# A change to a kernel

A Trainium2 kernel in raw Bass. Each change is traced through the code before it is run; then its result is given, and at the end why.

## The inputs

From the reference program:

~~~python
D_MODEL = 1024
BATCH = 1
SEQ = 512
DEPTH = 1
DEC_BATCH = 8
DEC_SEQ = 4
PAST_LEN = 4096
PAGE_SIZE = 128
S5_WIDTH = D_MODEL // 2
S5_GROUP = 16
S5_GROUPS = S5_WIDTH // S5_GROUP
S5_STATE = 64
RET_HEADS = 4
RET_DK = D_MODEL // 8
RET_DV = D_MODEL // 8
RET_WIDTH = RET_HEADS * RET_DV
RET_CHUNK = 128
MIX_WIDTH = S5_WIDTH + RET_WIDTH
IN_WIDTH = S5_WIDTH + RET_HEADS * (2 * RET_DK + 2 * RET_DV)
IN_SPLITS = (S5_WIDTH,
             S5_WIDTH + RET_HEADS * RET_DK,
             S5_WIDTH + 2 * RET_HEADS * RET_DK,
             S5_WIDTH + 2 * RET_HEADS * RET_DK + RET_WIDTH)
D_FF = ((8 * D_MODEL // 3 + 255) // 256) * 256
N_MOD = 9
ROPE_BASE = 10000.0
EPS = 1e-6
kernel_name = 'hymba_s5_retnet_macaron_adaln_step'
~~~

The reference program's inputs, by name, type and shape:

~~~text
x_prompt: float32 [1, 512, 1024]
x_sample: float32 [8, 4, 1024]
state_ssm_re: float32 [1, 8, 32, 64]
state_ssm_im: float32 [1, 8, 32, 64]
state_ret: float32 [1, 8, 4, 128, 128]
c_prompt: float32 [1, 1024]
c_sample: float32 [8, 1024]
w_ada: float32 [1, 1024, 9216]
b_ada: float32 [1, 9216]
norm_ffn1: float32 [1, 1024]
ffn1_w_in: float32 [1, 1024, 5632]
ffn1_w_out: float32 [1, 2816, 1024]
norm_mix: float32 [1, 1024]
w_in_mix: float32 [1, 1024, 2560]
s5_lambda_re: float32 [1, 32, 64]
s5_lambda_im: float32 [1, 32, 64]
s5_log_dt: float32 [1, 32]
s5_b_re: float32 [1, 32, 64, 16]
s5_b_im: float32 [1, 32, 64, 16]
s5_c_re: float32 [1, 32, 16, 64]
s5_c_im: float32 [1, 32, 16, 64]
s5_d: float32 [1, 512]
s5_w_glu: float32 [1, 512, 1024]
w_out_mix: float32 [1, 1024, 1024]
norm_ffn2: float32 [1, 1024]
ffn2_w_in: float32 [1, 1024, 5632]
ffn2_w_out: float32 [1, 2816, 1024]
w_ada_final: float32 [1024, 2048]
b_ada_final: float32 [2048]
norm_final: float32 [1024]
~~~

## The kernel

This version passes the check below. Parts that the changes do not touch are left out, as marked.

~~~python
from contextlib import ExitStack, contextmanager
import numpy as np
import concourse.bass as bass
from concourse import mybir
F32, F32R = mybir.dt.float32, mybir.dt.float32r
ALU, ACT = mybir.AluOpType, mybir.ActivationFunctionType
P = 128
D_MODEL, SEQ, DEC_BATCH, DEC_SEQ, PAST_LEN = 1024, 512, 8, 4, 4096
D_FF = ((8 * D_MODEL // 3 + 255) // 256) * 256
EPS = 1e-6
DT = D_MODEL // P
HALVES = 2
HP, HS = SEQ // 2, DEC_BATCH * DEC_SEQ // 2
HALF = HP + HS
NS = DEC_BATCH * DEC_SEQ
TOK = SEQ + NS
NC_ = 1 + DEC_BATCH
FT = D_FF // P
HT = FT // 2
KMAX = HT
HEADS, DK, DV = 4, P, P
CT, NT, SEG = 4, 16, 128
ADA_BLOCKS, ADA_UNITS, ADA_N = 22, 4, 512
MOD_TILES = ADA_BLOCKS * 4
SH1, SC1, G1, SH2, SC2, G2, SH3, SC3, G3, SHF, SCF = range(0, MOD_TILES, DT)
UP = [(0, HT, DT), (15, HT, DT), (48, HT, DT), (63, HT, DT)]
DOWN = [(11, 4, HT), (26, 4, HT), (59, 4, HT), (74, 4, HT)]
PROJ_U, PROJ_REST, GLU, OUT = (30, 2, DT), (32, 8, DT), (40, 4, 4), (44, 4, DT)
PHASES = [UP[0], DOWN[0], UP[1], DOWN[1], PROJ_U, PROJ_REST, GLU, OUT, UP[2], DOWN[2], UP[3], DOWN[3]]
PAIRS = 78
def k_tiles(pair):
    return next(k for first, n, k in PHASES if first <= pair < first + n)
_two = np.float64(2 * np.pi)
_p0 = 6.28125
# ... lines 35 to 43 stand in the diff
PRM_N = _at
HC = {"mask": (0, SEQ), "qmask": (SEQ, SEQ + DEC_BATCH * NS)}
HC_N = SEQ + DEC_BATCH * NS
HS_C = {}
_at = 0
for _name, _n in (("kdec", 5), ("g4", 1), ("smask", NS), ("bmask", DEC_BATCH)):
    HS_C[_name] = (_at, _at + _n)
    _at += _n
HS_N = _at
class Steps:
    def __init__(self, eng, sem):
        self.eng, self.sem, self.base, self.k = eng, sem, 0, 0
    def mark(self, ins):
        ins.then_inc(self.sem, 1)
        self.k += 1
    def wait(self):
        self.eng.wait_ge(self.sem, self.base + self.k)
    def step(self, ins):
        self.mark(ins)
        self.wait()
    @contextmanager
    def loop(self, start, end, per):
        before = self.base + self.k
# ... lines 67 to 71 left out
def build(nc, a):
    with ExitStack() as ctx:
        def sb(name, shape, dt=F32):
            return ctx.enter_context(nc.sbuf_tensor(name, shape, dt))
        sems = {}
        def sem(name):
            if name not in sems:
                sems[name] = ctx.enter_context(nc.semaphore(name))
            return sems[name]
        x = sb("x", [P, DT, HALVES, HALF])
        h_hi = sb("h_hi", [P, DT, HALVES, HALF], F32R)
        h_lo = sb("h_lo", [P, DT, HALVES, HALF], F32R)
        w_raw = [sb(f"w_raw{s}", [P, KMAX, P]) for s in range(2)]
        w_hi = [sb(f"w_hi{s}", [P, KMAX, P], F32R) for s in range(2)]
        w_lo = [sb(f"w_lo{s}", [P, KMAX, P], F32R) for s in range(2)]
        mod = sb("mod", [P, MOD_TILES, NC_])
        prm = sb("prm", [P, PRM_N])
        c_split = sb("c_split", [P, DT, 2 * NC_], F32R)
        lb = sb("lb", [P, CT, 2, P])
        lc = sb("lc", [P, NT, 2, 32])
        sumsq, root = (sb(n, [P, HALVES, HALF]) for n in ("sumsq", "root"))
        rms = sb("rms", [P, 6])
# ... lines 94 to 100 stand in the diff
        mv = sb("mv", [P, 5, 2])
        hrstd = sb("hrstd", [P, 5, 1])
        eps_t = sb("eps_t", [P, 1])
        epsm = sb("epsm", [P, 5, 2])
        x_last = sb("x_last", [P, 2, NT])
        carry = sb("carry", [P, 2, 4])
        ct4 = sb("ct4", [P, 4, 4])
        g = nc.sbuf_tensor("hid_hi", [P, HT, HALVES, HALF], F32R)
        hid_hi = g.__enter__()
        g2 = nc.sbuf_tensor("hid_lo", [P, HT, HALVES, HALF], F32R)
        hid_lo = g2.__enter__()
        glu_hi, glu_lo = hid_hi[:, 4:4 + CT], hid_lo[:, 0:CT]
        g2.__exit__(None, None, None)
        g.__exit__(None, None, None)
        proj = sb("proj", [P, 20, TOK])
        bus = sb("bus", [P, 2, NT, NS])
        norm_tmp, norm_out = (proj[:, n:n + DT].rearrange("p t (h c) -> p t h c", h=HALVES) for n in (DT, 0))
        sb("hid_rest", [P, 2 * HT * TOK - 20 * TOK - 2 * NT * NS])
        with ExitStack() as e_life:
            et = e_life.enter_context(nc.sbuf_tensor("et", [P, 2, NT, SEG], F32))
        with ExitStack() as late:
            def lsb(name, shape):
                return late.enter_context(nc.sbuf_tensor(name, shape, F32))
# ... lines 124 to 127 left out
        sb("et_region", [P, 2 * NT * SEG])
        with ExitStack() as life:
            ada_raw = [life.enter_context(nc.sbuf_tensor(f"ada_raw{u}", [P, 2, ADA_N], F32)) for u in range(ADA_UNITS)]
            ada_hi = [life.enter_context(nc.sbuf_tensor(f"ada_hi{u}", [P, 2, ADA_N], F32R)) for u in range(2)]
            ada_lo = [life.enter_context(nc.sbuf_tensor(f"ada_lo{u}", [P, 2, ADA_N], F32R)) for u in range(2)]
        with ExitStack() as life:
            def rsb(name, shape):
                return life.enter_context(nc.sbuf_tensor(name, shape, F32))
# ... lines 136 to 141 left out
        with ExitStack() as life:
            def rsb(name, shape):
                return life.enter_context(nc.sbuf_tensor(name, shape, F32))
# ... lines 145 to 153 left out
            xs_last = rsb("xs_last", [P, 2, NT, DEC_BATCH])
        sb("ada_region", [P, 2 * ADA_UNITS * 2 * ADA_N])
        def raw_of(b, u):
            if isinstance(b, int) and b in (1, 2):
# ... lines 158 to 164 stand in the diff
        pn = ctx.enter_context(nc.psum_tensor("pn", [P, 2, 512], F32))
        pa = ctx.enter_context(nc.psum_tensor("pa", [P, 512], F32))
        pt = ctx.enter_context(nc.psum_tensor("pt", [P, 512], F32))
        def prmv(name):
            return prm[:, PRM[name][0]:PRM[name][1]]
# ... lines 170 to 175 left out
        def sample(t):
            return t[:, :, HP:HALF]
# ... lines 178 to 185 left out
        def view(t, n):
            return flat(t)[:, 0:n]
# ... lines 188 to 195 left out
        ada_early = [[sem(f"ada_early{b}_{u}") for u in range(ADA_UNITS)] for b in (1, 2)]
        def ada_arrival(b, u):
            if isinstance(b, int) and b in (1, 2):
                return ada_early[b - 1][u], 16
# ... lines 200 to 205 stand in the diff
        sumsq_ready, ms_ready, root_ready = sem("sumsq_ready"), sem("ms_ready"), sem("root_ready")
        squares = sem("squares")
        scale1_ready = sem("scale1_ready")
        diag_ready, rstd_ready = sem("diag_ready"), sem("rstd_ready")
# ... lines 210 to 240 left out
        def _(sp):
# ... lines 242 to 297 left out
            for r in range(2):
                sp.dma_start(flat(tmp[r])[:, 0:NT * 32], a["s5_b"][r]).then_inc(b_in, 16)
# ... lines 300 to 316 left out
            sp.wait_ge(x_last_ready, 2 * CT)
# ... lines 318 to 351 left out
        def _(pool):
            st = Steps(pool, pool_step)
            def tt(out, in0, in1, op, moving=False):
                if moving:
                    pool.sem_inc(pool_settled, 1)
                return pool.tensor_tensor(out, in0, in1, op)
            def split_lo(pair, s, k):
                pool.wait_ge(hi_ready[s], pair + 1)
                tt(w_lo[s][:, 0:k], w_raw[s][:, 0:k], w_hi[s][:, 0:k].bitcast(F32), ALU.subtract).then_inc(lo_ready[s], 1)
# ... lines 361 to 387 left out
            def segment(ct, j):
# ... lines 389 to 396 left out
                tt(xc[b][:, 1], pa_, pb_, ALU.add).then_inc(xi_ready, 1)
            def rotate(m, swapped, ct, rotated):
# ... lines 399 to 402 left out
                tt(tile, tile, swap[:], ALU.add, moving=True).then_inc(rotated, 1)
            def channel_tile(ct, k_next):
# ... lines 405 to 416 left out
                pool.tensor_copy(x_last[:, 1, bass.ds(4 * ct, 4)], xc[1][:, 1, :, SEG - 1]).then_inc(x_last_ready, 1)
# ... lines 418 to 433 left out
            def head(h, split_g=False, last=False):
# ... lines 435 to 440 left out
                tt(h_lo[:, h + 4], tmp[1][:], h_hi[:, h + 4].bitcast(F32), ALU.subtract, moving=True).then_inc(r_lo_ready, 1)
                if split_g:
                    for m in (2 * h, 2 * h + 1):
                        pool.wait_ge(g_hi_ready, m + 1)
                        for n, part in ((HP, prompt), (HS, sample)):
                            at = 0 if part is prompt else SEQ
                            ins = tt(part(h_lo[:, m]), proj[:, m, at:at + 2 * n].rearrange("p (h n) -> p h n", h=2),
                                     part(h_hi[:, m]).bitcast(F32), ALU.subtract, moving=True)
# ... lines 449 to 456 left out
            normed_phase(2, UP[2])
            split_pairs(DOWN[2])
            split_pairs(UP[3])
            split_pairs(DOWN[3])
        @block.scalar
        def _(act):
            st = Steps(act, act_step)
            def copy(out, in_, scale=1.0):
                return nc.scalar.activation(out, in_, ACT.Copy, scale=scale)
            def split_hi(pair, s, k, first_use=False):
# ... lines 467 to 469 left out
                copy(w_hi[s][:, 0:k], w_raw[s][:, 0:k]).then_inc(hi_ready[s], 1)
            def ada_split(b, u):
                act.wait_ge(*ada_arrival(b, u))
                if not (isinstance(b, int) and b == 0 and u < 2):
                    act.wait_ge(ada_used, 4 * b + (u - 1))
                copy(ada_hi[u % 2][:], raw_of(b, u)).then_inc(ada_hi_ready, 1)
            def ada_read(b):
# ... lines 477 to 484 stand in the diff
            copy(c_split[:, :, 0:NC_], act_c.rearrange("p (t n) -> p t n", n=NC_)).then_inc(c_hi_ready, 1)
            lam = prmv("lam").rearrange("p (a t) -> p a t", a=3)
            def s5_step_sizes():
                nc.scalar.activation(s5t[:, 0], lam[:, 2], ACT.Exp).then_inc(s5_exp, 1)
            def s5_trig_values():
                act.wait_ge(s5_angle, 1)
                nc.scalar.activation(s5r[:], s5t[:, 1], ACT.Exp)
                nc.scalar.activation(s5pow[:, 1, 0], s5t[:, 2], ACT.Sin)
                nc.scalar.activation(s5pow[:, 0, 0], s5t[:, 3], ACT.Sin).then_inc(s5_trig, 1)
            def norm_root(j):
# ... lines 495 to 497 left out
                nc.scalar.activation(rms[:, 0:4], pn[:, 0, HALF:HALF + 4], ACT.Sqrt, bias=eps_t[:])
                nc.scalar.activation(rms[0:HS, 4:6], pn[0:HS, 0, HALF + 4:HALF + 6], ACT.Sqrt, bias=eps_t[0:HS]).then_inc(root_ready, 1)
# ... lines 500 to 519 left out
            def norm_hi(j, sc, sh):
                for i in range(DT // 2):
                    done = DT // 2 * j + i + 1
                    even, odd = 2 * i, 2 * i + 1
                    def even_hi():
                        act.wait_ge(tile_ready[0], done)
                        copy(prompt(h_hi[:, even]), prompt(norm_out[:, even])).then_inc(h_hi_ready[0], 1)
                    if i == 0:
                        even_hi()
                        act.wait_ge(hs_ready, j + 1)
                        copy(h_hi[:, :, :, HP:HALF], hs32).then_inc(hs_hi_ready, 1)
# ... lines 531 to 535 left out
                    copy(prompt(h_hi[:, odd]), prompt(norm_out[:, odd])).then_inc(h_hi_ready[1], 1)
            def up(phase, block0, normed=False):
                first = phase[0]
                def hidden(f, ada, first_use=False, k_next=DT, split=False):
                    pair = f + first
                    b = f + block0
                    if not split:
                        split_hi(pair, 1, DT)
                    if ada:
                        ada_split(b, 0)
                        ada_split(b, 1)
                    act.wait_ge(acc_ready[0], pair + 1)
                    if not first_use:
                        act.wait_ge(acc_free[1], pair)
                    nc.scalar.activation(tmp[0][:], acc[0][:, :, 0:HALF], ACT.Silu).then_inc(acc_free[0], 1)
                    split_hi(pair + 1, 0, k_next)
                    if ada:
                        ada_split(b, 2)
                        ada_split(b, 3)
                    act.wait_ge(acc_free[1], pair + 1)
                    copy(hid_hi[:, f], h32[0][:]).then_inc(hid_hi_ready, 1)
                    if ada:
                        ada_read(b)
                n_ada = 9 if block0 else 1
                hidden(0, bool(block0), first_use=(first == 0), split=normed)
                if block0:
                    with act.Fori(1, n_ada) as f:
                        hidden(f, True)
                with act.Fori(n_ada, HT - 1) as f:
                    hidden(f, False)
                hidden(HT - 1, False, k_next=KMAX)
# ... lines 567 to 576 left out
            up(UP[0], 4, normed=True)
            act.wait_ge(c_in, 16)
            st.step(nc.scalar.activation(lc[:, :, 1, :], lc[:, :, 1, :], ACT.Copy, scale=-1.0))
            splits(DOWN[0])
            act.wait_ge(bbar_turned, 1)
            copy(lb[:], pn[:].rearrange("p r (t n) -> p t r n", t=CT)).then_inc(lb_ready, 1)
            act.wait_ge(table_done, 1)
            up(UP[1], 13)
            splits(DOWN[1])
            split_hi(PROJ_U[0], 1, DT)
            norm_root(1)
            norm_hi(1, SC2, SH2)
            def mixer_order(t):
                return (t[:, 0:SEQ].rearrange("p (h n) -> p h n", h=2), t[:, SEQ:TOK].rearrange("p (h n) -> p h n", h=2))
# ... lines 591 to 595 left out
            def read_swapped(s):
                lower, upper = slice(0, P // 2), slice(P // 2, P)
                for to, from_ in ((lower, upper), (upper, lower)):
                    out_p, out_s = mixer_order(swap[to])
                    copy(out_p, prompt(acc[s][from_]))
                    ins = copy(out_s, sample(acc[s][from_]))
# ... lines 602 to 620 left out
            def read_bu(ct, j):
# ... lines 622 to 624 left out
                copy(bu[j % 2][:], pn[:].rearrange("p r (t n) -> p r t n", t=4)).then_inc(bu_ready, 1)
            def channel_tile(ct, k_next, first=False, last=False):
# ... lines 627 to 630 left out
                copy(bus[:, :, bass.ds(4 * ct, 4), :],
                     pt[:, 0:2 * 4 * NS].rearrange("p (r t n) -> p r t n", r=2, t=4)).then_inc(bus_ready, 1)
# ... lines 633 to 642 left out
                copy(lcs[:], lc[:, bass.ds(4 * ct, 4)]).then_inc(lcs_staged, 1)
# ... lines 644 to 664 left out
            act.wait_ge(krot_ready, CT)
            act.wait_ge(qrot_ready, CT)
            for s in range(2):
                act.wait_ge(acc_free[s], GLU[0])
            def copy_vk(h):
                if not (isinstance(h, int) and h == 0):
                    act.wait_ge(scores_ready, h)
                copy(vs, proj[:, 4 * h + 6]).then_inc(vs_ready, 1)
                copy(ks[:], proj[:, 4 * h + 5]).then_inc(ks_ready, 1)
            def read_vt(h):
                act.wait_ge(tv_ready, h + 1)
                copy(vt[:, 0:4], acc[1][:, 1].rearrange("p (t n) -> p t n", t=4)).then_inc(vt_ready, 1)
            def gelu(m):
# ... lines 678 to 681 left out
                copy(sample(h_hi[:, m]), in_s).then_inc(g_hi_ready, 1)
            def head(h, vt_next=True, vk_next=True):
# ... lines 684 to 688 left out
                copy(h_hi[:, h + 4], tmp[1][:]).then_inc(r_hi_ready, 1)
# ... lines 690 to 700 left out
            def glu_tile(i, k_next):
# ... lines 702 to 706 left out
                nc.scalar.activation(tmp[0][:], acc[0][:, :, 0:HALF], ACT.Sigmoid).then_inc(acc_free[0], 1)
                split_hi(pair + 1, 0, k_next)
                act.wait_ge(acc_free[1], pair + 1)
                copy(glu_hi[:, i], h32[0][:]).then_inc(m_hi_ready, 1)
# ... lines 711 to 718 left out
            split_hi(UP[2][0], 0, DT)
            split_hi(UP[2][0], 1, DT)
            norm_root(2)
            norm_hi(2, SC3, SH3)
            up(UP[2], 0, normed=True)
            splits(DOWN[2])
            up(UP[3], 0)
# ... lines 726 to 732 left out
        def _(dve):
            st = Steps(dve, dve_step)
            v = nc.vector
            tt = v.tensor_tensor
# ... lines 737 to 745 stand in the diff
                gain = prmv("gain")[:, DT * j:DT * j + DT].unsqueeze(2).broadcast_to([P, DT, NC_])
                st.step(v.scalar_tensor_tensor(out=mod[:, sc:sc + DT, :], in0=mod[:, sc:sc + DT, :], scalar=1.0, in1=gain,
                                               op0=ALU.add, op1=ALU.mult))
            def halve_gate(g_, blocks):
                dve.wait_ge(mod_ready, blocks)
                st.step(v.tensor_scalar(mod[:, g_:g_ + DT, :], mod[:, g_:g_ + DT, :], 0.5, None, ALU.mult))
            def norm_rstd(j):
                dve.wait_ge(root_ready, j + 1)
                st.mark(v.reciprocal(rms[:, 0:4], rms[:, 0:4]))
                st.step(v.reciprocal(rms[0:HS, 4:6], rms[0:HS, 4:6]))
                ident = prmv("ident")
                v.scalar_tensor_tensor(out=view4(tmp[0]), in0=rms[:, 0:4].unsqueeze(2).broadcast_to([P, 4, P]), scalar=float(D_MODEL),
                                       in1=ident.unsqueeze(1).broadcast_to([P, 4, P]), op0=ALU.mult, op1=ALU.mult)
                v.scalar_tensor_tensor(out=tmp[1][0:HS, :, 0:HS], in0=rms[0:HS, 4:6].unsqueeze(2).broadcast_to([HS, 2, HS]),
                                       scalar=float(D_MODEL), in1=ident[0:HS, 0:HS].unsqueeze(1).broadcast_to([HS, 2, HS]),
                                       op0=ALU.mult, op1=ALU.mult).then_inc(diag_ready, 1)
                dve.wait_ge(rstd_ready, j + 1)
            def norm_samples(out, sc, sh):
                rs = pn[:, :, HP:HALF].unsqueeze(1).broadcast_to([P, DT, HALVES, HS])
                st.step(tt(out, x[:, :, :, HP:HALF], rs, ALU.mult))
                for n, op in ((sc, ALU.mult), (sh, ALU.add)):
                    for h in range(HALVES):
                        o = out[:, :, h].rearrange("p t (b s) -> p t b s", s=DEC_SEQ)
                        by_seq = mod[:, n:n + DT, 1 + 4 * h:5 + 4 * h].unsqueeze(3).broadcast_to([P, DT, 4, DEC_SEQ])
                        ins = tt(o, o, by_seq, op)
                        if n == sc:
                            st.mark(ins)
# ... lines 773 to 776 left out
            def scaled_tiles(tiles):
                lo, n = tiles[0], len(tiles)
                tt(norm_tmp[:, lo:lo + n, :, 0:HP], x[:, lo:lo + n, :, 0:HP],
                   pn[:, :, 0:HP].unsqueeze(1).broadcast_to([P, n, HALVES, HP]), ALU.mult).then_inc(scaled, 1)
            def even_tile(j, m, out, sc, sh):
                dve.wait_ge(scaled, 5 * j + (1, 3, 4, 5)[m // 2])
                return v.tensor_scalar(prompt(out), prompt(norm_tmp[:, m]), mod[:, m + sc, 0:1], mod[:, m + sh, 0:1], ALU.mult, ALU.add)
            def norm(j, sc, sh, scaled_before=0):
                if not scaled_before:
                    norm_rstd(j)
                def odd_lo(m):
                    dve.wait_ge(h_hi_ready[1], DT // 2 * j + m // 2 + 1)
                    tt(prompt(h_lo[:, m]), prompt(norm_out[:, m]), prompt(h_hi[:, m]).bitcast(F32), ALU.subtract)\
                        .then_inc(h_lo_ready[1], 1)
                for n, tiles in enumerate(steps):
# ... lines 792 to 797 left out
                            odd_lo(m - 1)
                        else:
                            norm_samples(hs32, sc, sh).then_inc(hs_ready, 1)
                    else:
# ... lines 802 to 813 stand in the diff
                            read_mod(b - 1)
# ... lines 815 to 820 stand in the diff
                    if not (isinstance(f, int) and f == 0):
                        dve.wait_ge(hid_lo_ready, f + HT * UP.index(phase))
                    tt(h32[0][:], tmp[0][:], acc[1][:, :, 0:HALF], ALU.mult).then_inc(acc_free[1], 1)
                    dve.wait_ge(acc_free[1], pair + 1)
                    dve.wait_ge(hid_hi_ready, f + (HT * UP.index(phase) + 1))
                    tt(hid_lo[:, f], h32[0][:], hid_hi[:, f].bitcast(F32), ALU.subtract).then_inc(hid_lo_ready, 1)
                if block0:
# ... lines 828 to 836 stand in the diff
                        hidden(f, False)
            def residual(pair, s, m, gate_, square, last=False):
                dve.wait_ge(acc_ready[s], pair + 1)
                st.mark(v.scalar_tensor_tensor(out=prompt(x[:, m]), in0=prompt(acc[s]), scalar=mod[:, m + gate_, 0:1],
                                               in1=prompt(x[:, m]), op0=ALU.mult, op1=ALU.add))
                tt(gs[s][:].rearrange("p h (b s) -> p h b s", s=DEC_SEQ), sample4(acc[s]),
                   per_seq(mod[:, m + gate_, 1:NC_]), ALU.mult).then_inc(acc_free[s], 1)
                dve.wait_ge(acc_free[s], pair + 1)
                st.step(tt(sample(x[:, m]), sample(x[:, m]), gs[s][:], ALU.add))
                if square:
                    st.step(tt(tmp[s][:], x[:, m], x[:, m], ALU.mult))
                    if not last:
                        st.step(tt(sumsq[:], sumsq[:], tmp[s][:], ALU.add))
            def residuals(phase, gate_, square, extra=None, extra_steps=0):
                if square:
# ... lines 852 to 866 stand in the diff
            ada_lo_split(0, 0)
            ada_lo_split(0, 1)
            lam = prmv("lam").rearrange("p (a t) -> p a t", a=3)
            dve.wait_ge(s5_exp, 1)
            st.mark(tt(s5t[:, 1], lam[:, 0], s5t[:, 0], ALU.mult))
            st.step(tt(s5t[:, 2], lam[:, 1], s5t[:, 0], ALU.mult))
            magic = 1.5 * 2.0 ** 23
            st.step(v.tensor_scalar(s5t[:, 4], s5t[:, 2], float(1 / (2 * np.pi)), magic, ALU.mult, ALU.add))
            st.step(v.tensor_scalar(s5t[:, 4], s5t[:, 4], magic, None, ALU.subtract))
            for part in TWO_PI:
                st.step(v.scalar_tensor_tensor(out=s5t[:, 2], in0=s5t[:, 4], scalar=-part, in1=s5t[:, 2],
                                               op0=ALU.mult, op1=ALU.add))
            st.step(v.tensor_scalar(s5t[:, 2], s5t[:, 2], PI_LOW, -PI_LOW, ALU.min, ALU.max))
            st.step(v.tensor_scalar(s5t[:, 5], s5t[:, 2], -1.0, None, ALU.mult))
            st.step(tt(s5t[:, 3], s5t[:, 2], s5t[:, 5], ALU.max))
            v.tensor_scalar(s5t[:, 3], s5t[:, 3], -1.0, float(np.pi / 2), ALU.mult, ALU.add).then_inc(s5_angle, 1)
            ada_lo_split(0, 2)
            ada_lo_split(0, 3)
# ... lines 885 to 894 stand in the diff
            pr, pi = s5pow[:, 0], s5pow[:, 1]
            t0, t1, t2, t3 = (s5t[:, n] for n in (4, 5, 6, 7))
            def unit_length(k):
                st.mark(tt(t0, pr[:, k], pr[:, k], ALU.mult))
                st.step(tt(t1, pi[:, k], pi[:, k], ALU.mult))
                st.step(tt(t0, t0, t1, ALU.add))
# ... lines 901 to 909 stand in the diff
                        st.step(tt(t2, pr[:, k - 1], pi[:, k - 1], ALU.mult))
# ... lines 911 to 934 stand in the diff
            br, bi = by_tile(tmp[0]), by_tile(tmp[1])
            beta_r, beta_i = (s5beta[:, n].unsqueeze(2).broadcast_to([P, NT, 32]) for n in range(2))
            st.mark(tt(by_tile(h32[0]), br, beta_r, ALU.mult))
            st.step(tt(by_tile(root), bi, beta_i, ALU.mult))
            st.mark(tt(by_tile(h32[0]), by_tile(h32[0]), by_tile(root), ALU.subtract))
            st.mark(tt(by_tile(h32[1]), br, beta_i, ALU.mult))
            st.step(tt(by_tile(sumsq), bi, beta_r, ALU.mult))
            tt(by_tile(h32[1]), by_tile(h32[1]), by_tile(sumsq), ALU.add).then_inc(bbar_ready, 1)
            st.mark(v.memset(et[:, 0, :, 0:1], 1.0))
            st.step(v.memset(et[:, 1, :, 0:1], 0.0))
            def table(i):
                for k in range(7):
                    n = 2 ** k
                    er, ei = (et[:, r, bass.ds(4 * i, 4), 0:n] for r in range(2))
                    o_r, o_i = (et[:, r, bass.ds(4 * i, 4), n:2 * n] for r in range(2))
                    qr, qi = (s5pow[:, r, k, bass.ds(4 * i, 4)].unsqueeze(2).broadcast_to([P, 4, n]) for r in range(2))
                    u0, u1, u2, u3 = (view4(t)[:, :, 0:n] for t in (tmp[0], tmp[1], root, sumsq))
                    st.mark(tt(u0, er, qr, ALU.mult))
                    st.mark(tt(u1, ei, qi, ALU.mult))
                    st.mark(tt(u2, er, qi, ALU.mult))
                    st.step(tt(u3, ei, qr, ALU.mult))
                    st.mark(tt(o_r, u0, u1, ALU.subtract))
                    st.step(tt(o_i, u2, u3, ALU.add))
            residuals(DOWN[0], G1, False, extra=table, extra_steps=42)
            dve.sem_inc(table_done, 1)
            dve.wait_ge(bbar_turned, 1)
            up(UP[1], 13)
            halve_gate(G3, 22)
            scale_mod(1, SC2, 22)
            scale_mod(2, SC3, 22)
            scale_mod(3, SCF, 22)
            residuals(DOWN[1], G1, True)
            norm(1, SC2, SH2)
# ... lines 968 to 970 left out
            def read_y(ct, j):
                gi = 4 * ct + j
                dve.wait_ge(y_ready, gi + 3)
                v.scalar_tensor_tensor(out=proj[:, ct, SEG * j:SEG * (j + 1)], in0=proj[:, ct, SEG * j:SEG * (j + 1)],
                                       scalar=prm[:, bass.ds(ct + PRM["skip"][0], 1)], in1=pa[:, 0:SEG],
                                       op0=ALU.mult, op1=ALU.add).then_inc(y_used, 1)
            def segment(ct, j):
                gi, b = 4 * ct + j, j % 2
                er, ei = et[:, 0, bass.ds(4 * ct, 4), :], et[:, 1, bass.ds(4 * ct, 4), :]
                u0, u1 = view4(tmp[0]), view4(tmp[1])
# ... lines 981 to 983 left out
                st.mark(tt(u0, bur, er, ALU.mult))
                st.step(tt(u1, bui, ei, ALU.mult))
                st.step(tt(z[b][:, 0], u0, u1, ALU.add))
                st.mark(tt(u0, bui, er, ALU.mult))
                tt(u1, bur, ei, ALU.mult).then_inc(bu_used, 1)
                dve.wait_ge(bu_used, gi + 3)
                st.step(tt(z[b][:, 1], u0, u1, ALU.subtract))
                for r in range(2):
                    for t in range(4):
                        first = 0.0 if j == 0 else carry[:, r, t:t + 1]
                        ins = v.tensor_tensor_scan(z[b][:, r, t], s5r[:, bass.ds(4 * ct + t, 1)].broadcast_to([P, SEG]),
# ... lines 995 to 1000 left out
                tt(xc[b][:, 0], u0, u1, ALU.subtract).then_inc(xr_ready, 1)
# ... lines 1002 to 1010 left out
                else:
                    dve.wait_ge(xr_ready, gi + 1)
                    v.tensor_copy(x_last[:, 0, bass.ds(4 * ct, 4)], xc[1][:, 0, :, SEG - 1]).then_inc(x_last_ready, 1)
# ... lines 1014 to 1029 left out
            dve.wait_ge(qrot_ready, CT)
            dve.wait_ge(krot_ready, CT)
            def operands(h):
# ... lines 1033 to 1043 left out
                at = 0
# ... lines 1045 to 1049 left out
            def head_normed(h):
# ... lines 1051 to 1064 left out
                v.scalar_tensor_tensor(out=sn[:].rearrange("p (c b) v -> p c (b v)", c=2),
                                       in0=s0[:].rearrange("p (c b) v -> p c (b v)", c=2), scalar=hsv(h, "g4"), in1=acc[0][:],
                                       op0=ALU.mult, op1=ALU.add).then_inc(sn_ready, 1)
# ... lines 1068 to 1082 left out
            dve.wait_ge(bus_ready, CT + 1)
# ... lines 1084 to 1098 left out
            skip = prmv("skip").unsqueeze(2).broadcast_to([P, CT, NS])
# ... lines 1100 to 1114 left out
            def glu_tile(i, first=False):
# ... lines 1116 to 1120 left out
                tt(h32[0][:], tmp[0][:], acc[1][:, :, 0:HALF], ALU.mult).then_inc(acc_free[1], 1)
                dve.wait_ge(acc_free[1], pair + 1)
                dve.wait_ge(m_hi_ready, i + 1)
                tt(glu_lo[:, i], h32[0][:], glu_hi[:, i].bitcast(F32), ALU.subtract).then_inc(m_lo_ready, 1)
# ... lines 1125 to 1141 left out
        def _(pe):
            mm = nc.tensor.matmul
            def unit_of(pair, s, tiles, rhs, first_use=False, ready=None):
# ... lines 1145 to 1154 left out
                for n, t in enumerate(tiles):
                    for c in range(2):
                        ins = mm(acc[s][:, c, 0:HALF], w_lo[s][:, t], rhs(t)[0][:, c], start=False, stop=(n == len(tiles) - 1))
                ins.then_inc(acc_ready[s], 1)
            def both_units(pair, k, ready, first_use=False):
# ... lines 1160 to 1164 left out
                for t in range(k):
                    ready(t)
                    for s in range(2):
                        for n, (w, r) in enumerate(((w_hi[s], h_hi), (w_hi[s], h_lo), (w_lo[s], h_hi))):
                            for c in range(2):
                                ins = mm(acc[s][:, c, 0:HALF], w[:, t], r[:, t, c], start=(t == 0 and n == 0),
# ... lines 1171 to 1175 left out
            def ada_unit(b, u):
                pe.wait_ge(ada_lo_ready, 4 * b + (u + 1))
                if u == 0 and not (isinstance(b, int) and b == 0):
                    pe.wait_ge(ada_row_ready, b)
                for w, part in ((ada_hi[u % 2], 0), (ada_lo[u % 2], 1)):
                    for k in range(2):
                        ins = mm(pa[0:2 * NC_, :], c_split[:, 2 * u + k], w[:, k],
                                 start=(u == 0 and part == 0 and k == 0), stop=(u == 3 and part == 1 and k == 1))
                ins.then_inc(ada_used, 1)
            def ada_turn(b):
                pe.wait_ge(ada_row_ready, b + 1)
# ... lines 1187 to 1193 stand in the diff
                def ready(t):
                    if t == 0:
                        pe.wait_ge(hs_lo_ready, j + 1)
                    pe.wait_ge(h_lo_ready[t % 2], 4 * j + t // 2 + 1)
# ... lines 1198 to 1200 left out
            def mean_square(j):
                pe.wait_ge(sumsq_ready, j + 1)
                for h in range(HALVES):
                    for c in range(3):
                        cols = slice(P * c, min(P * (c + 1), HALF))
                        rows, at = (P, 2 * h + c) if c < 2 else (HS, 4 + h)
                        parts = [sumsq] if j == 0 else [sumsq, tmp[1]]
                        for n, part in enumerate(parts):
                            ins = mm(pn[0:rows, 0, HALF + at:HALF + at + 1], part[:, h, cols], prmv("mean")[:, 0:1],
# ... lines 1210 to 1212 left out
                for h in range(HALVES):
                    mm(pn[:, h, 0:HP], prmv("mean"), view4(tmp[0])[:, 2 * h:2 * h + 2], start=True, stop=True)
                    ins = mm(pn[:, h, HP:HALF], prmv("mean")[0:HS], tmp[1][0:HS, h, 0:HS], start=True, stop=True)
                ins.then_inc(rstd_ready, 1)
            def up(phase, block0, j=None):
                first, n, k = phase
                def hidden(f, ada, first_use=False, ready=None, turned=None):
                    if ready:
                        both_units(f + first, k, ready, first_use)
                    else:
                        unit(f + first, 0, k, h_hi, h_lo)
                    if ada:
                        if not (isinstance(f, int) and f == 0):
                            ada_turn(f + (block0 - 1))
                        ada_unit(f + block0, 0)
                        ada_unit(f + block0, 1)
                    if turned is not None:
                        ada_turn(turned)
                    if not ready:
                        unit(f + first, 1, k, h_hi, h_lo)
                    if ada:
                        ada_unit(f + block0, 2)
                        ada_unit(f + block0, 3)
                ready = None if j is None else normed(j)
                if block0:
                    hidden(0, True, first_use=(first == 0), ready=ready)
                    with pe.Fori(1, 9) as f:
                        hidden(f, True)
                    hidden(9, False, turned=block0 + 8)
                    hidden(10, False)
                else:
                    hidden(0, False, ready=ready)
                    with pe.Fori(1, n) as f:
                        hidden(f, False)
# ... lines 1247 to 1249 left out
                unit(first, 1, k, hid_hi, hid_lo)
                with pe.Fori(1, n) as i:
                    unit(i + first, 0, k, hid_hi, hid_lo)
                    unit(i + first, 1, k, hid_hi, hid_lo)
# ... lines 1254 to 1259 stand in the diff
                ada_unit(b, 0)
                ada_unit(b, 1)
                ada_turn(b - 1)
                ada_unit(b, 2)
# ... lines 1264 to 1268 left out
            up(UP[0], 4, j=0)
            down(DOWN[0])
            pe.wait_ge(bbar_ready, 1)
            for r in range(2):
                for t in range(CT):
                    ins = nc.tensor.transpose(pn[:, r, P * t:P * (t + 1)], flat(h32[r])[:, P * t:P * (t + 1)], prmv("ident"))
            ins.then_inc(bbar_turned, 1)
            up(UP[1], 13)
# ... lines 1277 to 1282 left out
            def b_u(ct, j):
                pe.wait_ge(bu_ready, 4 * ct + (j + 1))
                for r in range(2):
                    for t in range(4):
                        ins = mm(pn[:, r, SEG * t:SEG * (t + 1)], lbs[:, r, t], proj[:, ct, SEG * j:SEG * (j + 1)],
# ... lines 1288 to 1337 left out
            ident = prmv("ident")
            for s in range(2):
                pe.wait_ge(acc_free[s], GLU[0])
            pe.wait_ge(bu_ready, 4 * CT + 1)
            pe.wait_ge(bus_ready, CT + 1)
            pe.wait_ge(y_used, 4 * CT + 1)
            def front(h):
# ... lines 1345 to 1347 left out
                nc.tensor.transpose(pn[0:NS, 1, DK:DK + DV], vs[:, SEQ:TOK], ident).then_inc(tv_ready, 1)
# ... lines 1349 to 1353 left out
                nc.tensor.transpose(pn[0:NS, 1, 0:DK], ks[:, SEQ:TOK], ident).then_inc(tk_ready, 1)
# ... lines 1355 to 1360 left out
            def middle(h):
# ... lines 1362 to 1372 left out
                for qt in range(4):
                    for t in range(qt + 1):
                        at = sum(SEQ - P * n for n in range(t)) + P * (qt - t)
                        mm(pt[:, DV * qt:DV * (qt + 1)], sc[:, at:at + P], vt[:, t], start=(t == 0), stop=(t == qt))
                mm(pa[0:NS, 0:DV], scs[:], vt[0:NS, 4], start=False, stop=True).then_inc(o_ready, 1)
# ... lines 1378 to 1382 left out
            def back(h, last=False):
# ... lines 1384 to 1388 left out
                nc.tensor.transpose(pn[:, 1, 2 * P:2 * P + NS], on[0:NS, 4], ident[0:NS, 0:NS]).then_inc(ot_ready, 1)
# ... lines 1390 to 1409 left out
            def mixed_ready(t):
                if t >= CT:
                    pe.wait_ge(r_lo_ready, t - CT + 2)
# ... lines 1413 to 1449 left out
def rope_table():
# ... lines 1451 to 1453 left out
    ang = (pos[None, :] * inv[:, None]).astype(np.float32).astype(np.float64)
    cos, sin = np.cos(ang), np.sin(ang)
    return np.stack([np.concatenate([cos, cos]), np.concatenate([-sin, sin])]).astype(np.float32)
_OUTS = {"y": (DT, P, TOK), "ssm_prompt": (P, 2 * NT), "ssm_sample": (P, 2 * NT * DEC_BATCH),
         "ret_prompt": (HEADS, DK, DV), "ret_sample": (HEADS, DK, DEC_BATCH * DV)}
def kernel(**inputs):
# ... lines 1460 to 1466 left out
    xp = v["x_prompt"].reshape(HALVES, HP, D_MODEL)
    xs_ = v["x_sample"].reshape(HALVES, HS, D_MODEL)
    xt = np.concatenate([xp, xs_], 1)
    feeds["x"] = np.ascontiguousarray(xt.reshape(HALVES, HALF, DT, P).transpose(3, 2, 0, 1)).reshape(P, -1)
# ... lines 1471 to 1476 left out
    order = list(range(CT)) + [CT + HEADS * part + h for h in range(HEADS) for part in range(4)]
# ... lines 1478 to 1480 left out
    wa = np.concatenate([one["w_ada"], v["w_ada_final"]], 1)
    feeds["ada"] = tiled(wa, (4, 2, P), (ADA_BLOCKS, ADA_N), (3, 0, 2, 1, 4)).reshape(ADA_BLOCKS, 4, P, 2 * ADA_N)
    prm = np.zeros((P, PRM_N), np.float32)
    def put(name, t):
# ... lines 1485 to 1492 stand in the diff
    put("skip", one["s5_d"].reshape(CT, P).T)
    def states(t):
        return np.moveaxis(t.reshape((NT, P) + t.shape[2:]), 0, 1)
    log_dt = np.repeat(one["s5_log_dt"][:, None], 64, 1)
    put("lam", np.stack([states(one["s5_lambda_re"]), states(one["s5_lambda_im"]), states(log_dt)], 1))
    c_all = np.concatenate([v["c_prompt"], v["c_sample"]], 0)
    put("c", c_all.reshape(NC_, DT, P).transpose(2, 1, 0))
    feeds["prm"] = prm
    def block_diagonal(t):
        out = np.zeros((P, NT, 32), np.float32)
# ... lines 1503 to 1519 left out
    y = out["y"].reshape(DT, P, HALVES, HALF).transpose(2, 3, 0, 1).reshape(HALVES, HALF, D_MODEL)
# ... lines 1521 to 1528 left out
~~~

## The check

Each version is built for the chip and then run in the instruction-level simulator with its race detector on. The run must end, and the outputs must be finite and agree with the reference within bounds. A version can fail by a data race, a semaphore race, a deadlock, NaN or inf, wrong values, a read of memory that it has not written, or a refusal by the build. The simulator fills memory that was never written with NaN and refuses most reads of bytes that still belong to an earlier tile. The race detector takes semaphore waits and drains, with what follows from them, as order. Queue order serves between TensorE's matmuls and transposes, except in the row-tile case below; on another engine it does not order a compute instruction's write after an earlier compute instruction's read, whatever the distance. It also counts as data races, when nothing orders them, two engines on one PSUM bank and 32-partition quadrant, reads included; two matmuls from different row tiles of one tiling mode into one bank and quadrant; and two Pool instructions in which different Q7 cores both read or both write the same 16 partitions, the cores being counted from each operand's start partition. A wait on an engine's compute instruction covers its earlier compute instructions. Most reads of SBUF or PSUM bytes last written under another tensor's name are refused, padding included.

## Change 1, to the kernel above

~~~diff
--- before.py
+++ after.py
@@ -35,9 +35,10 @@
 _p1 = float(np.float32(np.round((_two - _p0) * 2.0 ** 21) / 2.0 ** 21))
 TWO_PI = (_p0, _p1, float(np.float32(_two - _p0 - _p1)))
 PI_LOW = 3.1415925
+SEL_N = NC_ + NC_ % 2
 PRM = {}
 _at = 0
-for _name, _n in (("ident", P), ("mean", P), ("sel", NC_), ("bias", MOD_TILES), ("gain", 4 * DT), ("skip", CT),
+for _name, _n in (("ident", P), ("mean", P), ("sel", SEL_N), ("bias", MOD_TILES), ("gain", 4 * DT), ("skip", CT),
                   ("lam", 3 * NT), ("c", DT * NC_)):
     PRM[_name] = (_at, _at + _n)
     _at += _n
@@ -94,7 +95,11 @@
         hs32 = root[:].rearrange("p h n -> p (h n)")[:, 0:DT * NS].rearrange("p (t h n) -> p t h n", t=DT, h=HALVES)
         gs = [sb(f"gs{s}", [P, HALVES, HS]) for s in range(2)]
         tmp = [sb(f"tmp{s}", [P, HALVES, HALF]) for s in range(2)]
-        h32 = [sb(f"h32_{s}", [P, HALVES, HALF]) for s in range(2)]
+        row = nc.sbuf_tensor("ada_row", [P, ADA_N], F32R)
+        ada_row = row.__enter__()
+        row.__exit__(None, None, None)
+        h32 = [sb(f"h32_{s}", [P, HALVES, HALF]) for s in (1, 0)][::-1]
+        sel = sb("sel", [64, SEL_N], F32R)
         s5r, s5lam, s5beta, s5pow = sb("s5r", [P, NT]), sb("s5lam", [P, 2, NT]), sb("s5beta", [P, 2, NT]), sb("s5pow", [P, 2, 8, NT])
         s5t = sb("s5t", [P, 8, NT])
         stat = sb("stat", [P, 5, 6])
@@ -158,7 +163,6 @@
                 region = (et[:].rearrange("p r t n -> p (r t n)"), proj[:].rearrange("p t n -> p (t n)"))[b - 1]
                 return region[:, 2 * ADA_N * u:2 * ADA_N * (u + 1)].rearrange("p (k n) -> p k n", k=2)
             return ada_raw[u][:]
-        ada_row = h32[1][0:2 * NC_].rearrange("p h n -> p (h n)")[:, 0:ADA_N]
         rope = [t[:].rearrange("p h n -> p (h n)") for t in (sumsq, root)]
         vs = rope[0]
         acc = [ctx.enter_context(nc.psum_tensor(f"acc{s}", [P, 2, 512], F32)) for s in range(2)]
@@ -200,6 +204,7 @@
             return ada_in[u], 16 if isinstance(b, int) and b == 0 else 16 * b - 16
         ada_hi_ready, ada_lo_ready, ada_used = sem("ada_hi_ready"), sem("ada_lo_ready"), sem("ada_used")
         ada_row_ready, ada_turned, mod_ready = sem("ada_row_ready"), sem("ada_turned"), sem("mod_ready")
+        ada_row_hi, row_clear, sel_ready, zeros_ready = sem("ada_row_hi"), sem("row_clear"), sem("sel_ready"), sem("zeros_ready")
         prm_in, x_in, b_in, c_in = sem("prm_in"), sem("x_in"), sem("b_in"), sem("c_in")
         rope_in, h0_in, hc_in, s0_in, hsm_in = sem("rope_in"), sem("h0_in"), sem("hc_in"), sem("s0_in"), sem("hsm_in")
         silu_c, c_hi_ready, c_ready = sem("silu_c"), sem("c_hi_ready"), sem("c_ready")
@@ -477,8 +482,13 @@
                 act.wait_ge(ada_used, 4 * b + 4)
                 if not (isinstance(b, int) and b == 0):
                     act.wait_ge(ada_turned, b)
-                copy(ada_row, pa[0:2 * NC_, :]).then_inc(ada_row_ready, 1)
+                else:
+                    act.wait_ge(row_clear, 1)
+                copy(ada_row[0:2 * NC_], pa[0:2 * NC_, :]).then_inc(ada_row_hi, 1)
             act.wait_ge(prm_in, 16)
+            copy(sel[:], prmv("sel")[0:64]).then_inc(sel_ready, 1)
+            act.wait_ge(zeros_ready, 1)
+            copy(ada_row[0:64], view(tmp[0], ADA_N)[0:64]).then_inc(row_clear, 1)
             act_c = h32[0][:, 0, 0:DT * NC_]
             nc.scalar.activation(act_c, prmv("c"), ACT.Silu).then_inc(silu_c, 1)
             act.wait_ge(silu_c, 1)
@@ -737,9 +747,12 @@
             def ada_lo_split(b, u):
                 dve.wait_ge(ada_hi_ready, 4 * b + (u + 1))
                 tt(ada_lo[u % 2][:], raw_of(b, u), ada_hi[u % 2][:].bitcast(F32), ALU.subtract).then_inc(ada_lo_ready, 1)
+            def row_lo(b):
+                dve.wait_ge(ada_row_hi, b + 1)
+                tt(ada_row[32:32 + 2 * NC_], pa[0:2 * NC_, :], ada_row[0:2 * NC_].bitcast(F32), ALU.subtract).then_inc(ada_row_ready, 1)
             def read_mod(b):
                 dve.wait_ge(ada_turned, b + 1)
-                tt(mod[:, bass.ds(4 * b, 4), :], pt[:, 0:4 * NC_].rearrange("p (t n) -> p t n", n=NC_),
+                tt(mod[:, bass.ds(4 * b, 4), :], pt[:, 0:4 * SEL_N].rearrange("p (t n) -> p t n", n=SEL_N)[:, :, 0:NC_],
                    prmv("bias")[:, bass.ds(4 * b, 4)].unsqueeze(2).broadcast_to([P, 4, NC_]), ALU.add).then_inc(mod_ready, 1)
             def scale_mod(j, sc, blocks):
                 dve.wait_ge(mod_ready, blocks)
@@ -802,12 +815,14 @@
                         dve.wait_ge(hs_hi_ready, j + 1)
                         tt(h_lo[:, :, :, HP:HALF], hs32, h_hi[:, :, :, HP:HALF].bitcast(F32), ALU.subtract).then_inc(hs_lo_ready, 1)
                 odd_lo(DT - 1)
-            def up(phase, block0, before_last=None):
+            def up(phase, block0, between=None):
                 first = phase[0]
                 def hidden(f, ada, turned=None):
                     pair = f + first
                     b = f + block0
                     if ada:
+                        if not (isinstance(f, int) and f == 0):
+                            row_lo(b - 1)
                         ada_lo_split(b, 0)
                         ada_lo_split(b, 1)
                         if not (isinstance(f, int) and f == 0):
@@ -815,6 +830,7 @@
                         ada_lo_split(b, 2)
                         ada_lo_split(b, 3)
                     if turned is not None:
+                        row_lo(turned)
                         read_mod(turned)
                     dve.wait_ge(acc_free[0], pair + 1)
                     dve.wait_ge(acc_ready[1], pair + 1)
@@ -828,9 +844,11 @@
                     hidden(0, True)
                     with dve.Fori(1, 9) as f:
                         hidden(f, True)
+                    if between:
+                        between[0]()
                     hidden(9, False, turned=block0 + 8)
-                    if before_last:
-                        before_last()
+                    if between:
+                        between[1]()
                     hidden(10, False)
                 else:
                     with dve.Fori(0, HT) as f:
@@ -852,15 +870,16 @@
                     st.step(v.memset(sumsq[:], 0.0))
                 n = phase[1] - 1 if square else phase[1]
                 with st.loop(0, n, (8 if square else 4) + extra_steps) as i:
-                    if extra:
-                        extra(i)
                     for s in range(2):
                         residual(i + phase[0], s, 2 * i + s, gate_, square)
+                        if extra and s == 0:
+                            extra(i)
                 if square:
                     for s in range(2):
                         residual(n + phase[0], s, 2 * n + s, gate_, square, last=(s == 1))
                     dve.sem_inc(sumsq_ready, 1)
             v.memset(eps_t[:], EPS).then_inc(eps_ready, 1)
+            v.memset(view(tmp[0], ADA_N), 0.0).then_inc(zeros_ready, 1)
             dve.wait_ge(c_hi_ready, 1)
             tt(c_split[:, :, NC_:2 * NC_], h32[0][:, 0, 0:DT * NC_].rearrange("p (t n) -> p t n", n=NC_),
                c_split[:, :, 0:NC_].bitcast(F32), ALU.subtract).then_inc(c_ready, 1)
@@ -885,10 +904,13 @@
             for b in range(1, 4):
                 for u in range(ADA_UNITS):
                     ada_lo_split(b, u)
+                    if u == 0:
+                        row_lo(b - 1)
                 read_mod(b - 1)
             norm_rstd(0)
             for tiles in steps[:2]:
                 scaled_tiles(tiles)
+            row_lo(3)
             read_mod(3)
             scale_mod(0, SC1, 4)
             dve.sem_inc(scale1_ready, 1)
@@ -901,9 +923,9 @@
                 st.step(v.tensor_scalar(t0, t0, -0.5, 1.5, ALU.mult, ALU.add))
                 st.mark(tt(pr[:, k], pr[:, k], t0, ALU.mult))
                 st.step(tt(pi[:, k], pi[:, k], t0, ALU.mult))
-            def s5_constants():
+            def powers(ks_):
                 dve.wait_ge(s5_trig, 1)
-                for k in range(8):
+                for k in ks_:
                     if k:
                         st.mark(tt(t0, pr[:, k - 1], pr[:, k - 1], ALU.mult))
                         st.mark(tt(t1, pi[:, k - 1], pi[:, k - 1], ALU.mult))
@@ -911,24 +933,24 @@
                         st.mark(tt(pr[:, k], t0, t1, ALU.subtract))
                         st.step(v.tensor_scalar(pi[:, k], t2, 2.0, None, ALU.mult))
                     unit_length(k)
-                st.mark(tt(s5lam[:, 0], s5r[:], pr[:, 0], ALU.mult))
-                st.step(tt(s5lam[:, 1], s5r[:], pi[:, 0], ALU.mult))
-                st.mark(tt(t0, lam[:, 0], lam[:, 0], ALU.mult))
-                st.mark(tt(t1, lam[:, 1], lam[:, 1], ALU.mult))
-                st.step(v.tensor_scalar(t2, s5lam[:, 0], 1.0, None, ALU.subtract))
-                st.step(tt(t0, t0, t1, ALU.add))
-                st.step(v.reciprocal(t3, t0))
-                st.mark(tt(t0, t2, lam[:, 0], ALU.mult))
-                st.step(tt(t1, s5lam[:, 1], lam[:, 1], ALU.mult))
-                st.step(tt(t0, t0, t1, ALU.add))
-                st.step(tt(s5beta[:, 0], t0, t3, ALU.mult))
-                st.mark(tt(t0, s5lam[:, 1], lam[:, 0], ALU.mult))
-                st.step(tt(t1, t2, lam[:, 1], ALU.mult))
-                st.step(tt(t0, t0, t1, ALU.subtract))
-                st.step(tt(s5beta[:, 1], t0, t3, ALU.mult))
             norm(0, SC1, SH1, scaled_before=2)
-            up(UP[0], 4, before_last=s5_constants)
+            up(UP[0], 4, between=(lambda: powers(range(3)), lambda: powers(range(3, 8))))
             halve_gate(G1, 13)
+            st.mark(tt(s5lam[:, 0], s5r[:], pr[:, 0], ALU.mult))
+            st.step(tt(s5lam[:, 1], s5r[:], pi[:, 0], ALU.mult))
+            st.mark(tt(t0, lam[:, 0], lam[:, 0], ALU.mult))
+            st.mark(tt(t1, lam[:, 1], lam[:, 1], ALU.mult))
+            st.step(v.tensor_scalar(t2, s5lam[:, 0], 1.0, None, ALU.subtract))
+            st.step(tt(t0, t0, t1, ALU.add))
+            st.step(v.reciprocal(t3, t0))
+            st.mark(tt(t0, t2, lam[:, 0], ALU.mult))
+            st.step(tt(t1, s5lam[:, 1], lam[:, 1], ALU.mult))
+            st.step(tt(t0, t0, t1, ALU.add))
+            st.step(tt(s5beta[:, 0], t0, t3, ALU.mult))
+            st.mark(tt(t0, s5lam[:, 1], lam[:, 0], ALU.mult))
+            st.step(tt(t1, t2, lam[:, 1], ALU.mult))
+            st.step(tt(t0, t0, t1, ALU.subtract))
+            st.step(tt(s5beta[:, 1], t0, t3, ALU.mult))
             dve.wait_ge(b_in, 32)
             def by_tile(t):
                 return flat(t)[:, 0:NT * 32].rearrange("p (t c) -> p t c", t=NT)
@@ -1187,7 +1209,7 @@
                 if not (isinstance(b, int) and b == 0):
                     pe.wait_ge(mod_ready, b)
                 for t in range(4):
-                    ins = mm(pt[:, NC_ * t:NC_ * (t + 1)], ada_row[:, P * t:P * (t + 1)], prmv("sel")[0:2 * NC_],
+                    ins = mm(pt[:, SEL_N * t:SEL_N * (t + 1)], ada_row[0:64, P * t:P * (t + 1)], sel[:],
                              start=True, stop=True)
                 ins.then_inc(ada_turned, 1)
             def normed(j):
@@ -1254,6 +1276,7 @@
             pe.wait_ge(prm_in, 16)
             pe.wait_ge(c_ready, 1)
             pe.wait_ge(c_hi_ready, 1)
+            pe.wait_ge(sel_ready, 1)
             for u in range(4):
                 ada_unit(0, u)
             def ada_block(b):
@@ -1485,8 +1508,9 @@
         prm[:, slice(*PRM[name])] = t.reshape(P, -1)
     put("ident", np.eye(P, dtype=np.float32))
     put("mean", np.full((P, P), 1.0 / D_MODEL, np.float32))
-    sel = np.zeros((P, NC_), np.float32)
-    sel[np.arange(2 * NC_), np.arange(2 * NC_) % NC_] = 1.0
+    sel = np.zeros((P, SEL_N), np.float32)
+    for at in (0, 32):
+        sel[at + np.arange(2 * NC_), np.arange(2 * NC_) % NC_] = 1.0
     put("sel", sel)
     put("bias", np.concatenate([one["b_ada"], v["b_ada_final"]]).reshape(MOD_TILES, P).T)
     put("gain", np.concatenate([one[n] for n in ("norm_ffn1", "norm_mix", "norm_ffn2")] + [v["norm_final"]]).reshape(4 * DT, P).T)
~~~

### Trace

1. The hunks, in order.
- `SEL_N` = 9 + 1 = 10; the "sel" field of `prm` grows by one column.
- New `ada_row` [128, 512] F32R is opened and closed at once; `h32_1` is allocated next, then `h32_0`; new `sel` [64, 10] F32R.
- The old view `ada_row` of `h32[1]` goes.
- New semaphores `ada_row_hi`, `row_clear`, `sel_ready`, `zeros_ready`.
- ACT: `ada_read` increments `ada_row_hi`; new copies into `sel` and `ada_row[0:64]`.
- DVE: new `row_lo` writes `ada_row[32:50]` from `pa` and `ada_row[0:18]`; `read_mod` steps by 10 in `pt`.
- DVE `up`: `row_lo` calls, `between` hooks.
- `residuals`: `extra(i)` moves between `s == 0` and `s == 1`; memset of `tmp[0]`.
- Prologue `row_lo` calls; `powers` split; `s5lam`/`s5beta` moved after `halve_gate`.
- PE: `ada_turn` takes `ada_row[0:64]` and `sel`; a wait on `sel_ready`.
- Host `sel` has ones in rows 0–17 and 32–49.

2. Aliasing of `ada_row` and `h32_1`. `ada_row` holds 2048 bytes per partition; `h32_1`, allocated right after it is closed, holds 2 × 272 × 4 = 2176 bytes. The first printed write of `h32[1]` is `tt(by_tile(h32[1]), br, beta_i, ...)`, on 128 partitions, columns 0:512, after `up(UP[0], 4, ...)`. PE transposes `flat(h32[r])` under that same name. Is the last read of `ada_row` before it ordered? PE `ada_turn(12)` precedes `dve.wait_ge(ada_turned, 13)` in `read_mod(12)`, so that overwrite is ordered.

3. Zeroing chain. DVE memsets `view(tmp[0], ADA_N)` and increments `zeros_ready`; ACT waits, copies rows 0:64, increments `row_clear`; `ada_read(0)` waits `row_clear >= 1`. The memset follows only the `eps_t` memset on DVE and precedes `wait_ge(c_hi_ready, 1)`, so no cycle forms. Is `tmp[0]` rewritten too early? `norm_rstd(0)` writes `view4(tmp[0])` after `row_lo(0)` waited `ada_row_hi >= 1`, a later ACT instruction, which covers the copy. The SP load of `s5_b` into `tmp` has its waits among the lines left out.

4. Ordering of `row_lo(b)`. Its write of rows 32:50 must follow PE's read in `ada_turn(b-1)`. ACT waits `ada_turned >= b` before copy b, and `row_lo(b)` waits `ada_row_hi >= b + 1`, which closes it. Its read of `pa` must precede the next block's matmul: `ada_unit(b+1, 0)` waits `ada_row_ready >= b + 1`, now incremented by `row_lo(b)`. ACT's next write of rows 0:18 waits `ada_turned >= b + 1`, which follows `ada_row_ready >= b + 1`. ACT and DVE read the `pa` bank in turn through `ada_row_hi`.

5. Counts and cycles. `row_lo` runs for 0, 1, 2 in the prologue loop, then 3, then 4..11 (f = 1..8), 12 (`turned`), 13..20, 21: 22 calls, equal to `ADA_BLOCKS`. Prologue, b = 1: DVE does `ada_lo_split(1, 0)` (needs `ada_hi_ready >= 5`), then `row_lo(0)` (needs `ada_read(0)`, which needs `ada_used >= 4`). PE `ada_unit(1, 0)` needs `ada_lo_ready >= 5` and `ada_row_ready >= 1`. ACT's order of `ada_read(0)` against `ada_split(1, u)` is in the lines left out. In `up`, f = 1: ACT does `ada_read(4)` at the end of `hidden(0)`, after `hid_hi`, which needs `acc_free[1]` from DVE `hidden(0)`, issued before `row_lo(4)`. f = 8 has the same shape. For `hidden(9)`, `row_lo(12)` needs `ada_read(12)` from ACT's f = 8. None of these waits points backwards.

6. Legality of the new operands. `row_lo` has `in0 = pa[0:18]` in PSUM, `in1 = ada_row[0:18]` in SBUF, and output from partition 32. The Trainium skill, "VectorE: DVE Perf Modes", states that the compiler compares the start partitions of the SBUF inputs of `tensor_tensor`; there is one SBUF input here, so nothing differs, and the output start enters only the rule on held instructions. One PSUM input is within the limit. The matmul has K = 64, M = 128, N = 10, both operands F32R from partition 0; outputs lie in `pt[:, 0:40]`, inside one bank. Whether F32R with 64 rows and 10 columns has a further restriction, the Trainium skill does not say. Growth is 44 bytes and padding.

7. Values. Rows 0–8 of `pa` are the product with the high part of c, rows 9–17 with the low part. `sel` sums rows n, 9+n, 32+n and 41+n into column n; column 9 stays zero and `read_mod` drops it with `[:, :, 0:NC_]`. For blocks 0–12, rows 18–31 and 50–63 hold the copied zeros. Each matmul has `start=True, stop=True` on its own columns, so nothing accumulates across them.

8. Who writes rows 18–31 and 50–63 under the name `ada_row` before block 13? The zero copy runs once, in the ACT prologue. Step 2 found that DVE then writes `by_tile(h32[1])` twice over all 128 partitions and columns 0:`NT * 32` = 512, which are exactly the 2048 bytes `ada_row` occupies if `h32_1` starts at its address; the reversed allocation order `(1, 0)` puts it there, as `proj` follows `hid_hi`. In `up(UP[1], 13)`, ACT `ada_read(13)` rewrites only `ada_row[0:18]` (the `row_clear` branch holds for b == 0 alone) and `row_lo(13)` only `ada_row[32:50]`. PE at f = 1 calls `ada_turn(13)` and reads `ada_row[0:64, 0:128]`. Rows 18–31 and 50–63 were last written as `h32_1`. The check refuses most reads of bytes last written under another tensor's name. The zero rows of `sel` would cancel the finite values, but the read itself comes first. This occurs on every schedule.

9. Does a race on those bytes come earlier? ACT's write in `ada_read(13)` follows PE's transposes of `h32[1]` through `act.wait_ge(bbar_turned, 1)`; `row_lo(13)` follows `dve.wait_ge(bbar_turned, 1)`. Both are ordered.

10. Moved DVE work. `powers` waits `s5_trig >= 1` on each call; k = 3 reads k = 2, whose `unit_length` ends on a `st.step`. `powers(range(3))` now precedes `hidden(9)`; the call site of `s5_trig_values` is left out. The `s5lam` block uses `t0..t3` after the same steps. `table(i)` now sits after residual `s == 0`, which ends on a `st.step`; with `square` False the residuals leave `tmp` alone, and the trip count stays 4 + 42 marks.

11. Weighing. Steps 3 to 7, 9 and 10 close on printed waits, apart from ACT's prologue order, the waits of the `s5_b` load and the place of `s5_trig_values`, which are unseen. A build refusal of the F32R matmul or the shifted output is possible but has no stated rule behind it. The fault in step 8 is certain once the run reaches the second `up`. The forecast is a refused read in `ada_turn(13)` of `ada_row` rows still holding `h32_1` data.

Verdict before the run: it reads memory that it has not written, or goes out of bounds (chance of passing: 14 in 100).

### Result

The version read memory that it had not written, or went out of bounds.

~~~text
RuntimeError: Attempt to read data for sbuf tensor ada_row (id: 27) accessed memory that's potentially conflicting with
  - h32_1 (line 76, 
~~~

## Trying a fix

Step 8 found this fault: the message's `ada_row` read hits bytes held as `h32_1`, before it is cut. A repair must rewrite all 64 rows under `ada_row` after `bbar_turned`; separate storage would cost 2048 bytes, while `pn` offers finite values to scale by zero.

~~~diff
--- before.py
+++ after.py
@@ -590,4 +590,6 @@
             splits(DOWN[0])
             act.wait_ge(bbar_turned, 1)
+            copy(ada_row[0:64], pn[0:64, 0, :], scale=0.0).then_inc(row_clear, 1)
+            act.wait_ge(row_clear, 2)
             copy(lb[:], pn[:].rearrange("p r (t n) -> p t r n", t=CT)).then_inc(lb_ready, 1)
             act.wait_ge(table_done, 1)
~~~

The transposes fill all 512 columns of `pn[:, 0]`, so the scaled copy writes finite zeros over rows 0 to 63. It follows the last printed use of `h32[1]` and precedes `ada_read(13)`; `lb_ready` and `ada_row_hi` cover it. The second `row_clear` increment follows the first wait, so its count is safe, and no space is added. A left-out use of `h32[1]` before `ada_turn(21)`, or a second fault hidden by the refused read, remains possible but less likely. Chance of passing: 82 in 100.

The patched version passed the check.

The run confirms that rewriting `ada_row[0:64]` cures the refused read, and no second fault shows; the patched version was not run on a chip. "A repair must rewrite all 64 rows" is too wide: `ada_read(13)` and `row_lo(13)` write 36 of them, so only rows 18–31 and 50–63 were owed. The patch keeps the change and adds an ACT copy and wait before `lb`; that wait was not tested alone.

## Why change 1 failed

The rule is the check's: most reads of bytes last written under another tensor's name are refused, this matmul's too, even where the product with them is zero. In the passing kernel `ada_row` was a view of `h32[1]`, so both shared one name, and PE read only the 18 rows just written.

By the code, only the checker objects: the stale rows hold computed finite values and meet zero rows of `sel` (not run on a chip). On the same reading the patch changes no value that reaches `mod`: it puts zeros, written under the name `ada_row`, where finite values were already multiplied by zero.

The trace in hindsight. Step 8 decided it. It assumed that `h32_1` starts at the address of `ada_row`; the message confirms the overlap. The pass of the patched version settles step 6's doubt, since the build accepted the F32R matmul and the output at partition 32. It also settles for this check what rested on left-out lines: ACT's prologue order (step 5), the `s5_b` load waits (step 3) and the call site of `s5_trig_values` (step 10). The trace named no second fault, and none appeared.

To carry over. When two separately named tensors share bytes and an instruction reads more of one than each trip writes, list every write under the other name and check that all the bytes read, padding included, are rewritten under the reader's name before the next read.
